# Transformer block with gated linear attention, softmax attention, squared-ReLU FFN, final norm

A Trainium2 kernel in Tile, and a series of changes to it. Each change is traced through the code, then its result is given.

The kernel writes its work as generator streams whose operations a `Plan` issues to PE, ACT, DVE, POOL and SP, with `take`/`give` counting banks and slots and `wait`/`fire` ordering streams. Projection and feed-forward products use a high and a low part of each operand and three matmuls, and both feed-forward layers are built from seven block products that share PSUM banks. `ffn` alternates two units of the first layer with one `ff2` chunk of the second, whose sums DVE adds to or subtracts from the residual tiles `x3`. In the last chunk `tail` finishes `x3[t, 1]`, gathers the mean square in `ssq[t]`, corrects a reciprocal square root and scales the rows by `fw`. Product 5 of that chunk puts the last 256 columns of row block 1 into a separate bank `f2V` of tag `"o"`.

## The inputs

The reference program's inputs, by name, type and shape:

~~~text
x: float32 [1, 512, 1024]
norm1_w: float32 [1, 1024]
w_in: float32 [1, 1024, 3088]
gla_w_a2: float32 [1, 16, 128]
gla_b_a: float32 [1, 128]
gla_norm_w: float32 [1, 256]
w_out: float32 [1, 1024, 1024]
norm2_w: float32 [1, 1024]
w_ff1: float32 [1, 1024, 4096]
w_ff2: float32 [1, 4096, 1024]
rel_bias: float32 [32, 12]
final_norm_w: float32 [1024]
~~~

## The kernel

This version passes the check below. Parts that the changes do not touch are left out, as marked.

~~~python
import math
from contextlib import ExitStack
import numpy as np
import concourse.bass as bass
import concourse.tile as tile
from concourse import mybir
from concourse._compat import with_exitstack
F32 = mybir.dt.float32
F32R = mybir.dt.float32r
I32 = mybir.dt.int32
AF = mybir.ActivationFunctionType
OP = mybir.AluOpType
AX = mybir.AxisListType
S = 512
D = 1024
KT = D // 128
NT = S // 128
NB = S // 128
EPS = 1e-6
BIG = 1e30
LEVELS = (64, 32, 16, 8, 4, 2, 1)
KBS = ((2,), (1, 3), (0,))
KO = (0, 1, 3, 4, 2, 5, 6, 7)
TAU = 1.0 / 16.0
LC, LT, LW, LN, WARM = 1.0, 0.5, 1.0, 0.0, 9
BIGS, SLOTS, WPAIRS, SCRATCH = 43, 22, 5, 2048
NC = 5
ZL, PL = 4.5, 3.2
XP = (0, 1, 2, 3, 4)
NH = 4
def part_name(ap):
    name = ap.tensor.name
    if name[:2] in ("xh", "xl"):
        return f"{name}:{ap.offset // 512 % 2}"
    if name[:2] in ("yh", "yl", "yr"):
        return f"{name}:{ap.offset // 128 % 2}"
    return name
class Op:
    def __init__(self, eng, method, args, kw):
        self.eng, self.method, self.args, self.kw = eng, method, args, kw
        self.out = args[0]
# ... lines 42 to 81 left out
    def __init__(self, name):
        self.name = name
    def __getattr__(self, method):
        return lambda *args, **kw: Op(self.name, method, args, kw)
class Any:
    def __init__(self, *ops, late=None):
        self.ops = ops
        self.late = late or {}
PE, ACT, DVE, POOL, SP = (Engine(n) for n in ("tensor", "scalar", "vector", "gpsimd", "sync"))
class Plan:
    LAT = 0.12
    def __init__(self, nc, resources):
        self.nc = nc
        self.part = dict(scalar=128, vector=128)
        self.clock = dict(tensor=0.0, scalar=0.0, vector=0.0, gpsimd=0.0, sync=0.0, dge=0.0, dma=0.0)
        self.ready = {}
        self.done = {}
        self.free = {k: [0.0] * n for k, n in resources.items()}
        self.streams = []
        self.now = 0.0
    def spawn(self, gen, prio=0):
        self.streams.append(dict(gen=gen, prio=prio, item=None, at=self.now, sent=None, n=len(self.streams)))
    def fire(self, key, t=None):
        self.done[key] = self.now if t is None else t
    def give(self, res):
        self.free[res].append(self.now)
    def start(self, op, at):
        shift = 0.12 * (op.eng in self.part and min(op.part, self.part[op.eng]) < 128)
        return max([self.clock[op.eng] + shift, at] + [self.ready.get(n, 0.0) for n in op.ins])
# ... lines 111 to 123 left out
    def best(self, st):
        def end(o):
            return self.start(o, st["at"]) + o.cost + st["item"].late.get(o.eng, 0.0)
        return min(st["item"].ops, key=end) if isinstance(st["item"], Any) else st["item"]
# ... lines 128 to 175 left out
def hybrid_block_kernel(ctx: ExitStack, tc: tile.TileContext, x0_d, xT_d, x_d, w0_d, wv_d, wqk_d, w1_d, w2_d,
                        ba_d, wa2_d, gw_d, nw2_d, fw_d, rb_d, oh_d, cst_d, lm_d, out_d):
    nc = tc.nc
    consts = ctx.enter_context(tc.tile_pool(name="consts", bufs=1))
    wp = ctx.enter_context(tc.tile_pool(name="wp", bufs=BIGS))
    sp = ctx.enter_context(tc.tile_pool(name="sp", bufs=1))
    dr = ctx.enter_context(tc.tile_pool(name="dr", bufs=1, space=bass.MemoryType.DRAM))
    ps = ctx.enter_context(tc.tile_pool(name="ps", bufs=2, space=bass.MemoryType.PSUM))
    ctx.enter_context(tc.manual_schedule())
    BANKS = dict(mm=2, s=2, pt=2, o=1, g=1)
# ... lines 186 to 188 left out
    def slot(name, dt=F32, shape=(128, 512)):
        return sp.tile(list(shape), dt, name=name, tag="slot", bufs=SLOTS)
    def big(name, dt=F32, shape=(128, 1024)):
        return wp.tile(list(shape), dt, name=name, tag="big", bufs=BIGS)
    def small(name, shape):
        return sp.tile(list(shape), F32, name=name, tag="small_" + "_".join(map(str, shape)), bufs=16 if shape[1] <= 2 else 8 if shape[1] == 4 else 3)
    def bank(tag, name):
        return ps.tile([128, 512], F32, name=name, tag=tag, bufs=BANKS[tag])
    def f32(ap):
        return ap.bitcast(F32)
    def copy(out, src):
        return Any(ACT.activation(out, src, AF.Copy), DVE.tensor_copy(out, src), late=dict(vector=late["copy"]))
    def tt(out, a, b, op, dve=None):
        return Any(DVE.tensor_tensor(out, a, b, op=op), POOL.tensor_tensor(out, a, b, op=op),
                   late=dict(vector=late["tt"] if dve is None else dve))
    nw = consts.tile([128, 2, KT], F32)
    cst = consts.tile([128, 260], F32)
# ... lines 206 to 209 left out
    rb = consts.tile([128, 128], F32R)
    rbx = consts.tile([128, 12], F32)
    bav = consts.tile([128, 1], F32)
    wa2 = consts.tile([128, 128], F32R)
    wax = consts.tile([128, 128], F32)
    gw = slot("gw", shape=(128, 256))
    ones = consts.tile([128, 128], F32R)
    eps = consts.tile([128, 1], F32)
    rstd = consts.tile([128, NT], F32)
    nrstd = consts.tile([128, NT], F32)
# ... lines 220 to 229 left out
    tab = dr.tile([12, 640], F32, name="tab")
    zr = [[consts.tile([128, 32], F32, name=f"{n}{i}") for n in ("rz", "rzt")] for i in range(2)]
# ... lines 232 to 240 left out
    def piece(key, src, n=1024):
        pieces.append((key, src, n))
# ... lines 243 to 280 left out
    def rest(key, lo, dram):
        yield POOL.dma_start(lo, dram, accum_op=OP.add)
        fire(("w", key))
    def give_w():
        give("w")
        give("big")
        give("big")
# ... lines 288 to 301 left out
    def paired(u):
        first = ((0, (0, 3)), (1, (0, 3)), (0, (5, 1)), (1, (1,)), (0, (2,)), (1, (2,)), (0, (4,)), (1, (4,)), (0, (6,)), (1, (5,)), (1, (6,)))
        return [(u + v, n) for v, ns in (((0, range(7)), (1, range(7))) if u else first) for n in ns]
    B1 = {}
    def fetch1():
        yield ("wait", ("x3", NT - 1, 1))
        quads_ = ((0, 0), (1, 0), (1, 1), (0, 1))
        for u, q in [(0, (0, 0)), (0, (0, 1)), (0, (1, 0)), (1, (0, 0)), (1, (0, 1)), (0, (1, 0, 1)), (1, (1, 0)), (1, (1, 1)), (0, (1, 1))] + [(u, q) for u in range(2, 8) for q in quads_]:
# ... lines 310 to 332 left out
    def added1(t, *sums):
        for q, n in sums:
            if n in (2, 4):
                yield ("wait", ("cut1", 0, {2: 1, 4: 0}[n]))
            yield POOL.dma_start(t, w1_d[0, q[0], q[1]], accum_op=OP.add)
            if n:
                B1[0][n] = t
                fire(("B1", 0, n))
    PLAIN = {0: (0, 0), 3: (0, 1), 6: (1, 1)}
    BYDMA = ((1, 0), (1, 3), (0, 6))
# ... lines 343 to 371 left out
    def cut1(u, n):
        yield ("wait", ("B1", u, n))
        yield from parts(("1", u, n), B1[u][n], dram=w1_d[u, PLAIN[n][0], PLAIN[n][1]] if (u, n) in BYDMA else None)
        fire(("cut1", u, n))
        for _ in range((0, 0, 1, 1, 1, 1, 1)[n] if u == 0 else (0, 0, 1, 0, 1, 2, 1)[n]):
            give("big")
        for _ in range((0, 0, 1, 1, 1, 1, 1)[n] if u == 0 else (0, 0, 0, 0, 1, 2, 1)[n]):
            give("raw1")
# ... lines 380 to 402 left out
    def sums2(c, ns):
        def added(ts, q):
            for ip in range(2):
                yield POOL.dma_start(ts[ip], w2_d[c, q[0], q[1], ip], accum_op=OP.add)
# ... lines 407 to 468 left out
    B = {}
    def products(c):
        if not c:
            return ((0, "X", True, ((0, 0, 1),)), (4, "W", True, ((1, 1, 1),)), (6, "W", False, ((1, 0, 1),)), (2, "X", False, ((1, 0, 1),)),
                    (3, "X", False, ((1, 1, 1),)), (1, "Y", True, ((0, 0, 1),)), (5, "X", False, ((0, 1, 1),)))
        m = ((0, "X", True, ((0, 0, 1),)), (4, "W", True, ((1, 1, -1),)), (1, "Y", True, ((0, 0, 1),)), (6, "W", False, ((1, 0, 1),)),
             (2, "X", False, ((1, 0, 1),)), (3, "X", False, ((1, 1, -1),)), (5, "X", False, ((0, 1, -1),)))
        return m if c == NC - 1 else m[:3] + m[4:] + m[3:4]
# ... lines 477 to 527 left out
    def newton(y, m, t):
        yield DVE.tensor_tensor(t, y, y, op=OP.mult)
        yield DVE.scalar_tensor_tensor(t, t, -0.5, m, op0=OP.mult, op1=OP.mult)
        yield DVE.scalar_tensor_tensor(y, t, 1.5, y, op0=OP.add, op1=OP.mult)
    def rsqrt(y, m, t):
        yield ACT.activation(y, m, AF.Ln)
        yield ACT.activation(y, y, AF.Exp, scale=-0.5)
        yield from newton(y, m, t)
    def load_small():
        yield ("wait", "zeros")
        for t, d in ((cst, cst_d[:, :260]), (masks, cst_d[:, 260:]), (rbx[:32], rb_d[:32]), (rb[64:67, :12], rb_d[32:]), (bav, ba_d), (wax[:16], wa2_d)):
            yield POOL.dma_start(t, d)
        for i in range(2):
            yield POOL.dma_start(oneh[i][:67], oh_d[:, i * 320:(i + 1) * 320])
        fire("consts")
        spawn(bias_table(oneh), 1)
        spawn(stacked(), 1)
        yield POOL.dma_start(lmask, lm_d)
        yield POOL.dma_start(gw, bass.AP(tensor=gw_d.tensor, offset=gw_d.offset, ap=[[0, 128], [1, 256]]))
# ... lines 547 to 581 left out
    def stacked():
        yield ACT.activation(rb[:32, :12], rbx[:32], AF.Copy)
        yield DVE.tensor_tensor(rb[32:64, :12], rbx[:32], f32(rb[:32, :12]), op=OP.subtract)
        yield ACT.activation(wa2[:16], wax[:16], AF.Copy)
        yield ACT.activation(wa2[32:48], wax[:16], AF.Copy)
        yield DVE.tensor_tensor(wa2[64:80], wax[:16], f32(wa2[:16]), op=OP.subtract)
        fire("stacked")
    def bias_table(oneh):
        yield ("wait", "b")
        for i in range(2):
            yield ("take", "go"[i])
            vt = bank("go"[i], "vt")
            yield PE.matmul(vt[:, :320], rb, oneh[i], start=True, stop=True)
            vals = slot("vals", shape=(12, 320))
            yield DVE.tensor_copy(vals, vt[:12, :320])
            give("go"[i])
            yield POOL.dma_start(tab[:, i * 320:(i + 1) * 320], vals)
        fire("tab")
# ... lines 600 to 604 left out
    G = []
    hs = [{} for _ in range(NC)]
    def halves(c, f):
        j, ip, i = f // 4, f // 2 % 2, f % 2
        if (j, ip) not in hs[c]:
            yield ("take", "big")
            hs[c][j, ip] = big("h", F32, (128, 2, 2, 256))
        return hs[c][j, ip][:, :, i]
    def split2(ap):
        return ap.rearrange("p (a b) -> p a b", a=2)
# ... lines 615 to 840 left out
    def attention(e):
        yield ("wait", "tab")
        yield ("wait", "attn")
        def table(p):
            t = slot("nb")
            return t, SP.dma_start(t, bass.AP(tensor=tab.tensor, offset=tab.offset + (2 * p + e) * 640, ap=[[1, 128], [1, 512]]))
        for p in range(6):
# ... lines 848 to 855 left out
            P = [A1[:, 384:512], A2[:, 0:256], A1[:, 0:384], A0[:, 0:512]]
# ... lines 857 to 899 left out
    def values():
        for ps_ in ((0, 1), (2, 3), (4, 5)):
# ... lines 902 to 914 left out
            for p, po in zip(ps_, pos):
# ... lines 916 to 923 left out
                for kbs in () if p in XP else KBS:
                    th = [st.pop(("th", p, e, kbs))[0] for e in range(2)]
                    n = 0
                    for kb in kbs:
                        w_ = slice(n, n + 512 - 128 * kb)
                        n = w_.stop
                        for e in range(2):
                            rows = slice(64 * e, 64 * e + 64)
                            o = (p - 2 if p > 1 else p) * 128 + 64 * e
                            v = vS[int(p > 1), kb][:, o:o + 64]
                            ops.append(PE.matmul(po[rows, 128 * kb:], v, th[e][:, w_], start=(kb == 2), stop=(kb == 0),
                                                 skip_group_check=True))
            yield ops
# ... lines 937 to 941 left out
    def softmax(P, s, nb, key, z):
        mn = small("mn", (128, 1))
        yield DVE.tensor_tensor_reduce(P, s, nb, 1.0, 3e38, OP.add, OP.min, mn)
        give("s")
        yield ACT.activation(P, P, AF.Exp, bias=mn, scale=-1.0, accum_out=z[:, key[2]:key[2] + 1])
        fire(key)
    def row_sums(p, e, z):
# ... lines 949 to 952 left out
        fire(("z", p, e))
        if ("z", p, 1 - e) not in plan.done:
            return
        yield DVE.transpose(turn, rz)
        t = dr.tile([8, 128], F32, name=f"zt{p}")
        for a in range(4):
            yield SP.dma_start(t[:, a * 32:a * 32 + 32], turn[a * 32:a * 32 + 8])
        rzb[p] = slot("rzb")
        for e in range(2):
            yield SP.dma_start(rzb[p][64 * e:64 * e + 64], bass.AP(tensor=t.tensor, offset=t.offset + 512 * e, ap=[[0, 64], [1, 512]]))
        fire(("rz", p))
    def moved(p, e, P):
# ... lines 965 to 970 left out
        for qb, dst in ((3, tv[:, :, :4]), (2, tv[:, :, 4:7]), (1, t2v[:, :, 2 * e:2 * e + 2]), (0, tv[:, :, 7:])):
            yield ("wait", (p, e, qb))
            yield DVE.transpose(dst, P[qb].rearrange("p (b k j) -> p k b j", k=4, j=32))
        both = ("turned", p) in plan.done
        fire(("turned", p))
        d = dr.tile([128, 1024], F32, name=f"turn{2 * p + e}")
        yield SP.dma_start(d, t)
        give("big")
        if both:
            d2 = dr.tile([128, 512], F32, name=f"turn{12 + p}")
            yield SP.dma_start(d2, t2)
            fire(("sent", p))
        yield from back(th, d)
# ... lines 984 to 986 left out
    def back(dst, d):
        n = d.shape[1]
        for k in range(4):
            yield POOL.dma_start(dst[k * 32:k * 32 + 32].rearrange("p (a c) -> p a c", a=4),
                                 bass.AP(tensor=d.tensor, offset=d.offset + k * (n // 4), ap=[[n, 32], [32 * n, 4], [1, n // 4]]))
    def turned(pt, n, off, kbs, key):
        if kbs == (2,):
            th = slot("th")
        else:
            th = st["th", *key][:, 512 * (kbs == (0,)):]
        yield Any(ACT.activation(th[:, :n], pt[:, :n], AF.Copy), DVE.tensor_copy(th[:, :n], pt[:, :n]),
                  late=dict(vector=late["copy"]))
        give("pt")
        st["th", *key, kbs] = (th, off)
        fire(("th", *key, kbs))
    def dense(acc, w, ah, al, first, last, ks=range(8), cols=slice(0, 512), k0=0):
        wh, wl = w
        ks = list(ks)
        for i, k in enumerate(ks):
            w_ = slice((k0 + i) * 128, (k0 + i + 1) * 128)
            yield [PE.matmul(acc, ww[:, w_], xx[:, cols], start=(first and i + j == 0),
                             stop=(last and i == len(ks) - 1 and j == 2))
                   for j, (ww, xx) in enumerate(((wh, ah[k]), (wh, al[k]), (wl, ah[k])))]
    def v_out(g, t, acc):
        n = 512 if g else 256
        v = vS[g, t] = vT[(g, t - t % 2) if g else (0, 0)][:, t % (2 if g else 4)]
        yield ACT.activation(v, acc[:, :n], AF.Copy, scale=rstd[:, t:t + 1])
        fire(("v", g, t))
        if not g:
            sg, rg = (x[:, t % 2] for x in gates[t // 2])
            yield ACT.activation(rg, acc[:, n:], AF.Copy, scale=nrstd[:, t:t + 1])
        give("mm")
        if g:
# ... lines 1020 to 1025 left out
    def v_proj(g):
# ... lines 1027 to 1029 left out
        for c in range(4):
            yield ("wait", ("w", ("v", g, c)))
            hl.append(loaded.pop(("v", g, c)))
        for t in range(NT):
            yield ("take", "mm")
            acc = bank("mm", "vps")
            ts = slice(t * 128, (t + 1) * 128)
            for k in range(KT):
                wh, wl = hl[k // 2]
                w_ = slice((k % 2) * 512, (k % 2) * 512 + 512)
                yield [PE.matmul(acc, xx[:, ts], ww[:, w_], start=(k + j == 0), stop=(k == 7 and j == 2))
                       for j, (xx, ww) in enumerate(((xh[k], wh), (xl[k], wh), (xh[k], wl)))]
                if t == NT - 1 and k % 2:
                    give_w()
# ... lines 1044 to 1094 left out
    for _ in range(3):
        plan.free["big"].pop()
    def qk_proj(p):
        for i, out in enumerate((q_out, k_out)):
            yield ("wait", ("w", ("qk", p, i)))
            yield ("take", "mm")
            acc = bank("mm", "qkps")
            yield from dense(acc, loaded.pop(("qk", p, i)), xh, xl, True, True)
            give_w()
            spawn(out(p, acc), 0.5)
    gates = []
    def gate(i):
# ... lines 1107 to 1109 left out
        y, d = (slot(x, shape=(128, 2, 256)) for x in ("y", "d"))
        yield ACT.activation(sg, sg, AF.Exp)
        yield ACT.activation(y, sg, AF.Ln, bias=1.0)
        yield ACT.activation(y, y, AF.Exp, scale=-1.0)
        yield [DVE.scalar_tensor_tensor(d, sg, 1.0, y, op0=OP.add, op1=OP.mult),
               DVE.scalar_tensor_tensor(d, d, -2.0, y, op0=OP.add, op1=OP.mult),
               DVE.tensor_tensor(rg, d, rg, op=OP.mult)]
        G.append(rg.rearrange("p t c -> p (t c)"))
        if i:
            fire("G")
    x3 = {}
    yq = {}
    ssq = {}
    def square_sum(t, half):
        q = small("ssq", (128, 1))
        yield ACT.activation(slot("junk"), x3[t, half], AF.Square, accum_out=q)
        if t in ssq:
            yield DVE.scalar_tensor_tensor(ssq[t], q, 1.0 / D, ssq[t], op0=OP.mult, op1=OP.add)
            fire(("ssq", t))
        else:
            ssq[t] = small("m", (128, 1))
            yield DVE.tensor_scalar(ssq[t], q, 1.0 / D, EPS, op0=OP.mult, op1=OP.add)
    def inv_rms(t):
        yield ("wait", ("ssq", t))
        plan.done.pop(("ssq", t))
        m = ssq.pop(t)
        y, tmp = (small(x, (128, 1)) for x in ("y", "tmp"))
        yield ACT.activation(y, m, AF.Ln)
        yield ACT.activation(y, y, AF.Exp, scale=-0.5)
        yield DVE.scalar_tensor_tensor(tmp, y, m, y, op0=OP.mult, op1=OP.mult)
        yield DVE.scalar_tensor_tensor(y, tmp, -3.0, y, op0=OP.add, op1=OP.mult)
        st["inv", t] = y
    def x2_out(t, half):
        both = t in ssq
        yield from square_sum(t, half)
        if both:
            yield from inv_rms(t)
            y = st.pop(("inv", t))
            yield ("wait", "nw2")
            y0 = [slot("y0") for _ in range(2)]
            yield [DVE.scalar_tensor_tensor(y0[hf], x3[t, hf], y, st["nw2"][:, hf * 512:hf * 512 + 512], op0=OP.mult, op1=OP.mult)
                   for hf in range(2)]
            scaled.append(t)
            if len(scaled) == NT:
                give("big")
            for hf in range(2):
                spawn(y_out(t, hf, y0[hf]), 0)
    def load_nw():
        yield ("wait", ("values", 4))
        yield ("take", "big")
        st["nw2"] = t = big("nw2")
        yield SP.dma_start(t, bass.AP(tensor=nw2_d.tensor, offset=nw2_d.offset, ap=[[0, 128], [1, 1024]]))
        yield ACT.activation(t, t, AF.Copy, scale=-0.5)
        fire("nw2")
    scaled = []
    def y_out(t, half, y0):
        r = (("pt", "pt"), ("o", "g"))[t % 2][half]
        yield ("take", r)
        pt = bank(r, "yps")
        yield [PE.transpose(pt[:, i * 128:(i + 1) * 128], y0[:, i * 128:(i + 1) * 128], ident) for i in range(4)]
        src = pt.rearrange("p (k c) -> p k c", k=4)
        yield ("wait", ("yq", half, t // 2))
        *split_, raw = (x[:, :, t % 2 * 128:t % 2 * 128 + 128] for x in yq[half, t // 2])
        if split_:
            hi, lo = split_
            if half == t // 2:
                yield ACT.activation(hi, src, AF.Copy)
                yield DVE.tensor_tensor(lo, src, f32(hi), op=OP.subtract)
            else:
                yield ACT.activation(hi, src, AF.Copy, scale=-1.0)
                yield DVE.scalar_tensor_tensor(lo, src, -1.0, f32(hi), op0=OP.mult, op1=OP.subtract)
            fire(("y", t, half))
        yield ACT.activation(raw, src, AF.Copy)
        give(r)
        fire(("yr", t, half))
    def y_tiles():
        yield ("wait", ("values", 4))
        for j in (1, 0):
            for kh in range(2):
                kinds = (("yh", F32R), ("yl", F32R), ("yr", F32))[2 * (kh == j == 0):]
                for _ in kinds:
                    yield ("take", "big")
                yq[kh, j] = [big(n, d, (128, 4, 256)) for n, d in kinds]
                fire(("yq", kh, j))
    U = {}
    def y_sums():
        def split(n, src):
            yield ("take", "big")
            yield ("take", "big")
            hi, lo = big("Uh", F32R, (128, 4, 256)), big("Ul", F32R, (128, 4, 256))
            yield ACT.activation(hi, src, AF.Copy)
            yield DVE.tensor_tensor(lo, src, f32(hi), op=OP.subtract)
            U[n] = (hi, lo)
            fire(("U", n))
        def whole(n, half, j):
            for t in (2 * j, 2 * j + 1):
                yield ("wait", ("y", t, half))
            U[n] = yq[half, j][:2]
            fire(("U", n))
# ... lines 1209 to 1232 left out
    def square(h, key):
        yield Any(ACT.activation(h, h, AF.Square), DVE.tensor_tensor(h, h, h, op=OP.mult), late=dict(vector=1.0))
        fire(("hq", *key))
    def a_parts(c):
        def new(name, dt=F32):
            return slot(name, dt, (128, 2, 256))
        def split(n, src, sign=1):
            for ip in range(2):
                yield ("take", "part")
                hi, lo = new("Ah", F32R), new("Al", F32R)
                if sign > 0:
                    yield ACT.activation(hi, src[ip], AF.Copy)
                    yield DVE.tensor_tensor(lo, src[ip], f32(hi), op=OP.subtract)
                else:
                    yield ACT.activation(hi, src[ip], AF.Copy, scale=-1.0)
                    yield DVE.scalar_tensor_tensor(lo, src[ip], -1.0, f32(hi), op0=OP.mult, op1=OP.subtract)
                A[c, n, ip] = (hi, lo)
                fire(("A", c, n, ip))
        def quad(j, half):
            return [hs[c][j, ip][:, half] for ip in range(2)]
        def made(name, a, b, op):
            yield ("take", "big")
            d = big(name, F32, (128, 2, 2, 256))
            d = [d[:, ip] for ip in range(2)]
            for ip in range(2):
                yield DVE.tensor_tensor(d[ip], a[ip], b[ip], op=op)
            return d
        def ready(j, half):
            for ip in range(2):
                if c:
                    yield ("wait", ("hq", c, j, ip, half))
                else:
                    for i in range(2):
                        yield ("wait", ("h", 0, 4 * j + 2 * ip + i))
        def urgent(o):
            if c == NC - 1:
                yield ("prio", 1.4 + o)
        def give_h():
            give("big")
            give("big")
# ... lines 1273 to 1319 left out
    A = {}
    def tag(c, b):
        return (dict(X="mm", Y="s", W="s") if not c else dict(X="s", Y="mm", W="pt") if c < NC - 1 else dict(X="s", Y="pt", W="mm"))[b]
    def add(c, i, q, accs, cols=(slice(0, 512),)):
        n, b_, _, targets = products(c)[i]
        for blk, half, sign in targets:
            t = 2 * blk + q
            if not c:
                yield ("wait", ("x3", t, half))
            if c == NC - 1 and n != 5:
                yield ("prio", 1.3 + i + 2 * (n == 4))
            for acc, cs in zip(accs, cols):
                a, x = acc[:, :cs.stop - cs.start], x3[t, half][:, cs]
                yield DVE.tensor_tensor(x, a, x, op=OP.add) if sign > 0 else DVE.tensor_tensor(x, x, a, op=OP.subtract)
            if c in (0, NC - 1) and not any((blk, half) == g[:2] for p in products(c)[i + 1:] for g in p[3]):
                if not c:
                    spawn(x2_out(t, half), 0)
                else:
                    spawn(square_sum(t, half), 0)
                    spawn(weighted(t, half), 9)
        if not any(p[1] == b_ and not p[2] for p in products(c)[i + 1:]):
            give(tag(c, b_))
        fire(("add", c, b_, q))
    def tail(bk):
        ys = {}
        def total(t, acc, cs=slice(0, 512)):
            yield DVE.tensor_tensor(x3[t, 1][:, cs], x3[t, 1][:, cs], acc, op=OP.subtract)
        def squares(t, cs=slice(0, 512)):
            q = st["q", t] = small("ssq", (128, 1))
            yield ACT.activation(slot("junk")[:, cs], x3[t, 1][:, cs], AF.Square, accum_out=q)
        def mean(t):
            yield DVE.scalar_tensor_tensor(ssq[t], st.pop(("q", t)), 1.0 / D, ssq[t], op0=OP.mult, op1=OP.add)
        def estimate(t):
            ys[t] = y = small("y", (128, 1))
            yield ACT.activation(y, ssq[t], AF.Ln)
            yield ACT.activation(y, y, AF.Exp, scale=-0.5)
        def root(t):
            y, tmp = ys[t], small("tmp", (128, 1))
            yield DVE.scalar_tensor_tensor(tmp, y, ssq[t], y, op0=OP.mult, op1=OP.mult)
            yield DVE.scalar_tensor_tensor(y, tmp, -3.0, y, op0=OP.add, op1=OP.mult)
        def rows(t):
            return slice(t * 128, (t + 1) * 128)
        def second(t, cs=slice(0, 512)):
            n, fs = cs.stop - cs.start, slice(512 + cs.start, 512 + cs.stop)
            of = slot("of")[:, :n]
            yield DVE.scalar_tensor_tensor(of, x3[t, 1][:, cs], ys[t], fw[:, fs], op0=OP.mult, op1=OP.mult)
            yield SP.dma_start(out_d[rows(t), fs], of)
        def first_half(t, eng, dma=SP):
            xw = st.pop(("xw", t))
            yield (ACT.activation(xw, xw, AF.Copy, scale=ys[t]) if eng is ACT else
                   DVE.tensor_scalar(xw, xw, ys[t], None, op0=OP.mult))
            yield dma.dma_start(out_d[rows(t), :512], xw)
        c, one, two = NC - 1, slice(0, 256), slice(256, 512)
        yield ("wait", ("sum", c, 3, 0, 0))
        X = [bk["X", q][0] for q in range(2)]
        yield from total(2, X[0])
        fire(("add", c, "X", 0))
        yield from squares(2)
        yield from mean(2)
        yield from estimate(2)
        yield from root(2)
        yield ("wait", ("sum", c, 3, 1, 0))
        yield from total(3, X[1])
        yield from total(1, X[1][:, two], two)
        fire(("add", c, "X", 1))
        yield from second(2)
        yield ("wait", ("xw", 2))
        yield from first_half(2, ACT)
        yield from squares(3)
        yield from mean(3)
        yield from estimate(3)
        yield ("wait", ("sum", c, 5, 0, 0))
        yield from total(0, X[0])
        yield from squares(0)
        yield from root(3)
        yield from second(3)
        yield from mean(0)
        yield ("wait", ("sum", c, 5, 1, 0))
        yield from total(1, X[1][:, one], one)
        yield from estimate(0)
        yield ("wait", ("xw", 3))
        yield from first_half(3, DVE)
        yield from squares(1, one)
        yield from root(0)
        yield from mean(1)
        yield ("wait", ("xw", 0))
        yield from first_half(0, ACT)
        yield ("wait", ("sum", c, 5, 1, 1))
        yield from total(1, bk["X", 1][1][:, one], two)
        m, sq = small("m", (128, 1)), x3[1, 1][:, two]
        yield DVE.tensor_tensor_reduce(slot("junk")[:, two], sq, sq, 1.0 / D, ssq[1], OP.mult, OP.add, m)
        ssq[1] = m
        yield from estimate(1)
        yield from second(0)
        yield from root(1)
        yield from second(1, one)
        yield ("wait", ("xw", 1))
        yield from first_half(1, ACT, ACT)
        yield from second(1, two)
    def weighted(t, half):
        yield ("wait", "fw")
        yield ("wait", ("w", ("2", NC - 1, 5, 1)))
        if "last w" not in st:
            st["last w"] = small("lw", (128, 1))
            yield POOL.tensor_copy(st["last w"], f32(loaded["2", NC - 1, 5, 1][1][:, :1]))
        st["xw", t] = xw = slot("xw")
        yield POOL.tensor_tensor(xw, x3[t, half], fw[:, half * 512:half * 512 + 512], op=OP.mult)
        fire(("xw", t))
    fw = None
    def load_fw():
        nonlocal fw
        yield ("wait", ("cut2", NC - 1, 1))
        yield ("take", "big")
        fw = big("fw")
        yield SP.dma_start(fw, bass.AP(tensor=fw_d.tensor, offset=fw_d.offset, ap=[[0, 128], [1, 1024]]))
        yield ACT.activation(fw, fw, AF.Copy, scale=-0.5)
        fire("fw")
    def ffn():
        def tag1(u, b_):
            return dict(V="mm", W="o", X="g")[b_] if u > 1 else dict(V=("s", "mm"), W="og", X=("s", "mm"), Z="s")[b_][u]
        def unit_out(u, n, bk, kept):
            c, j = u // 2 + 1, u % 2
            def total(ip, half, acc, part, r):
                if (j, ip) not in hs[c]:
                    yield ("take", "big")
                    hs[c][j, ip] = big("h", F32, (128, 2, 2, 256))
                h = hs[c][j, ip][:, half].rearrange("p a b -> p (a b)")
                if part is None:
                    yield ACT.activation(h, acc, AF.Relu)
                else:
                    yield DVE.tensor_tensor(h, acc, part, op=OP.add if ip or not half else OP.subtract)
                if r:
                    give(r)
                else:
                    fire(("uy", u, n))
                if part is not None:
                    yield ACT.activation(h, h, AF.Relu, scale=1.0 if ip or half else -1.0)
                yield from square(h, (c, j, ip, half))
            if n == 5 and not u:
                return
            if n < 3:
                t = kept[n] = slot("up")
                yield ACT.activation(t, bk["Z" if n == 1 and not u else "VWV"[n]], AF.Copy)
                fire(("uy", u, n))
                if not u and n == 1:
                    give(tag1(u, "Z"))
                if not u and n == 2:
                    yield ("wait", ("uy", u, 1))
                    yield DVE.tensor_tensor(t, t, kept[1], op=OP.add)
                    yield from total(0, 0, bk["W"], t, tag1(u, "W"))
            elif n == 3:
                yield ("wait", ("uy", u, 0))
                yield from total(0, 1, bk["X"], kept[0], tag1(u, "X"))
            elif n == 4:
                yield from total(1, 0, bk["V"], kept[1], None)
            elif n == 5:
                yield from total(0, 0, bk["W"], kept[2], tag1(u, "W"))
            else:
                yield from total(1, 1, bk["V"], None, tag1(u, "V"))
        def units(u):
            bks, kepts = ({u: {}, u + 1: {}} for _ in range(2))
            for u, n in paired(u):
                bk, kept = bks[u], kepts[u]
                b_, new, after = (("V", True, None), ("W", True, None), ("V", False, 0), ("X", True, None),
                                  ("V", False, 2), ("W", False, 1), ("V", False, 4))[n]
                if not u and b_ == "W":
                    b_, new, after = ("W" if n == 5 else "Z"), True, None
                yield ("wait", ("w", ("1", u, n)))
                yield ("wait", ("U", n))
                if new:
                    r = tag1(u, b_)
                    yield ("take", r)
                    bk[b_] = bank(r, "f1" + b_)
                if after is not None:
                    yield ("wait", ("uy", u, after))
                wh, wl = loaded["1", u, n]
                uh, ul = U[n]
                for i in range(2):
                    for k in range(4):
                        w_ = slice(k * 256 + i * 128, k * 256 + i * 128 + 128)
                        yield [PE.matmul(bk[b_][:, i * 256:i * 256 + 256], ww[:, w_], xx[:, k], start=(new and i + k + m == 0),
                                         stop=(k == 3 and m == 2), skip_group_check=True)
                               for m, (ww, xx) in enumerate(((wh, uh), (wh, ul), (wl, uh)))]
                give_w()
                spawn(unit_out(u, n, bk, kept), 1)
        for u in range(0, 8, 2):
            spawn(a_parts(u // 2 + 1), 2)
            yield from units(u)
            if u == 6:
                for _ in range(6):
                    give("part")
            yield from ff2(u // 2 + 1)
    def ff2(c):
            bk = {}
            if c == NC - 1:
                spawn(tail(bk), -3)
            for o, (n, b_, new, _) in enumerate(products(c)):
                for q in range(2):
                    if new:
                        yield ("take", tag(c, b_))
                        bk[b_, q] = [bank(tag(c, b_), "f2" + b_)]
                end = c == NC - 1 and n in (2, 3, 5)
                if end and n == 5:
                    yield ("take", "o")
                    bk[b_, 1].append(bank("o", "f2V"))
                halves = (slice(0, 256), slice(256, 512))
                one = (slice(0, 512),)
                cut_ = {q: halves if len(bk[b_, q]) == 2 else one for q in range(2)}
                steps = [(ip, i, q, (j,)) for q in range(2) for j in range(len(cut_[q])) for ip in range(2) for i in range(2)] if end or not c or n in (2, 3, 5) else [
                    (ip, i, q, range(len(cut_[q]))) for ip in range(2) for i in range(2) for q in range(2)]
                seen = {}
                for ip, i, q, js in steps:
                    yield ("wait", ("A", c, n, ip))
                    yield ("wait", ("w", ("2", c, n, ip)))
                    ah, al = A[c, n, ip]
                    wh, wl = loaded["2", c, n, ip]
                    ts = slice(q * 128, q * 128 + 128)
                    m = seen[q, js[0]] = seen.get((q, js[0]), -1) + 1
                    if not new and m + js[0] == 0:
                        yield ("wait", ("add", c, b_, q))
                        plan.done.pop(("add", c, b_, q))
                    for h_ in js:
                        cs = cut_[q][h_]
                        ws = slice(i * 512 + cs.start, i * 512 + cs.stop)
                        yield [PE.matmul(bk[b_, q][h_][:, :cs.stop - cs.start], aa[:, i, ts], ww[:, ws], start=((new or h_ == 1) and m + j == 0),
                                         stop=(m == 3 and j == 2), skip_group_check=True)
                               for j, (aa, ww) in enumerate(((ah, wh), (al, wh), (ah, wl)))]
                    if i == 1 and q == 1 and js[-1] == len(cut_[q]) - 1:
                        if not c and n == 5:
                            give("big")
                            give("big")
                        else:
                            give_w()
                        give("part")
                    if m == 3 and c == NC - 1 and n in (3, 5):
                        fire(("sum", c, n, q, js[0]))
                    elif m == 3:
                        spawn(add(c, o, q, [bk[b_, q][h_] for h_ in js], [cut_[q][h_] for h_ in js]), -1 if end else 1 if c else 0)
    def main():
        yield from first()
        yield from v_proj(0)
        for p in range(6):
            yield from qk_proj(p)
        yield from v_proj(1)
        yield from ff2(0)
        yield from ffn()
# ... lines 1566 to 1578 left out
    for half in range(2):
        for t in range(NT):
            piece(("x3", t, half), x_d[t * 128:(t + 1) * 128, half * 512:half * 512 + 512])
    def first_x():
        for i, cs in enumerate((slice(0, 272), slice(272, 528))):
            yield SP.dma_start(x0n[:, cs], x0_d[:, cs])
            fire(("x", 0, i))
    def norm_weights():
        yield ("wait", ("x", 0, 0))
        yield DVE.tensor_copy(nw.rearrange("p a b -> p (a b)"), x0n[:, 256:272])
        fire("nw")
    def zeros():
        for z in (f32(rb), f32(wa2), f32(oneh[0]), f32(oneh[1]), alr, f32(alT)):
            yield POOL.memset(z, 0.0)
        for i in range(3):
            for e in range(2):
                yield POOL.memset(f32(klz[i][e][64 - 64 * e:128 - 64 * e]), 0.0)
        fire("zeros")
    def start():
# ... lines 1598 to 1603 left out
        nc.scalar.preload_act_table_set("natural_log_exp_and_others")
        plan.clock["scalar"] += 1.3
        yield DVE.memset(f32(ones), 1.0)
        yield DVE.memset(eps, EPS)
        for t, _ in zr:
            yield POOL.memset(t, 0.0)
        yield ("take", "mm")
        warm = bank("mm", "warm")
        for _ in range(WARM):
            yield PE.matmul(warm[:, :128], f32(ones), f32(ones), start=True, stop=True)
        give("mm")
    spawn(start(), -2)
# ... lines 1616 to 1636 left out
    spawn(values(), 0)
    plan.run()
def _bucket(n):
    n = np.maximum(n, 0)
    logv = np.log(np.maximum(n, 1).astype(np.float32) / 16).astype(np.float32) / np.float32(math.log(2048 / 16))
    large = np.minimum(16 + (logv * np.float32(16)).astype(np.int32), 31)
    return np.where(n < 16, n, large)
# ... lines 1644 to 1669 left out
def kernel(x, norm1_w, w_in, gla_w_a2, gla_b_a, gla_norm_w, w_out, norm2_w, w_ff1, w_ff2, rel_bias, final_norm_w):
# ... lines 1671 to 1676 left out
    wi = w_in[0]
    aq, ak, av, bq, bk, bv, br, ba, cq, ck, cv = np.split(
        wi, [384, 768, 1152, 1280, 1408, 1664, 1920, 1936, 2320, 2704], axis=1)
    def kt(w):
        return w.reshape(w.shape[0] // 128, 128, w.shape[1])
    w0 = kt(np.concatenate([bv, ba, bq, bk], axis=1))
    wv = np.stack([kt(np.concatenate(v, axis=1)).reshape(4, 2, 128, 512).transpose(0, 2, 1, 3).reshape(4, 128, 1024)
                   for v in ((av[:, :256], br), (av[:, 256:], cv))])
    def cols(w):
        m = w.shape[1] // 128
        return w.reshape(-1, 128, m, 128).transpose(2, 1, 0, 3)
    q_ = np.concatenate([cols(aq), cols(cq)])
    k_ = np.concatenate([cols(ak), cols(ck)])
    wqk = np.stack([q_, k_], axis=1).reshape(12, 128, 1024)
    wo = w_out[0].reshape(8, 128, 1024)[list(KO)].reshape(1024, 1024)
    w1 = w_ff1[0].reshape(2, 4, 128, 8, 2, 256).transpose(3, 4, 0, 2, 1, 5).reshape(8, 2, 2, 128, 1024)
# ... lines 1693 to 1695 left out
    ins = dict(x0=np.concatenate([xT[0, :, :256], nw.reshape(128, 16), xT[0, :, 256:]], axis=1), xT=xT[1:], x=x[0], w0=w0, wv=wv, wqk=wqk, w1=w1, w2=w2,
               ba=gla_b_a.reshape(128, 1), wa2=gla_w_a2[0], gw=gla_norm_w.reshape(1, 256), nw2=norm2_w.reshape(1, 1024), fw=final_norm_w.reshape(1, 1024),
               rb=np.concatenate([rel_bias, ind]), oh=oh, cst=cst, lm=lm)
    nc = _bacc.Bacc("TRN2", target_bir_lowering=False, num_devices=1, dynamic_dma_scratch_size=SCRATCH)
    arrays, args = {}, []
    for name, arr in ins.items():
        arr = np.ascontiguousarray(arr)
        arrays[f"in_{name}"] = arr
        args.append(nc.dram_tensor(f"in_{name}", arr.shape, mybir.dt.from_np(arr.dtype), kind="ExternalInput").ap())
    args.append(nc.dram_tensor("out_0", (512, 1024), F32, kind="ExternalOutput").ap())
# ... lines 1706 to 1710 left out
~~~

## The check

Each version is built for the chip and then run in the instruction-level simulator with its race detector on. The run must end, and the outputs must be finite and agree with the reference within bounds. A version can fail by a data race (a PSUM bank conflict among them), a semaphore race, a deadlock, NaN or inf, wrong values, a read of memory that it has not written, or a refusal by the build. The simulator fills memory that was never written with NaN and refuses most reads of bytes that still belong to an earlier tile. Tile gives a tile its slot at its first write; tiles of one tag take their slots in the order in which the code first writes them, while other ready work may be reordered; a deadlock over slots is found when the kernel is built.

## Change 1, to the kernel above

This one passes the check and is taken as given; some later changes start from it.

~~~diff
--- before.py
+++ after.py
@@ -1351,23 +1351,26 @@
             yield DVE.scalar_tensor_tensor(ssq[t], st.pop(("q", t)), 1.0 / D, ssq[t], op0=OP.mult, op1=OP.add)
         def estimate(t):
             ys[t] = y = small("y", (128, 1))
-            yield ACT.activation(y, ssq[t], AF.Ln)
-            yield ACT.activation(y, y, AF.Exp, scale=-0.5)
+            yield ACT.activation(y, ssq[t], AF.Abs_reciprocal_sqrt)
         def root(t):
             y, tmp = ys[t], small("tmp", (128, 1))
             yield DVE.scalar_tensor_tensor(tmp, y, ssq[t], y, op0=OP.mult, op1=OP.mult)
             yield DVE.scalar_tensor_tensor(y, tmp, -3.0, y, op0=OP.add, op1=OP.mult)
         def rows(t):
             return slice(t * 128, (t + 1) * 128)
-        def second(t, cs=slice(0, 512)):
+        def second(t, cs=slice(0, 512), src=None):
             n, fs = cs.stop - cs.start, slice(512 + cs.start, 512 + cs.stop)
             of = slot("of")[:, :n]
-            yield DVE.scalar_tensor_tensor(of, x3[t, 1][:, cs], ys[t], fw[:, fs], op0=OP.mult, op1=OP.mult)
+            x_, f_ = (x3[t, 1][:, cs], fw[:, fs]) if src is None else (src, st["fwn"])
+            yield DVE.scalar_tensor_tensor(of, x_, ys[t], f_, op0=OP.mult, op1=OP.mult)
             yield SP.dma_start(out_d[rows(t), fs], of)
+        def product(t):
+            st["z", t] = z = slot("xw")
+            yield POOL.tensor_tensor(z, x3[t, 1], fw[:, 512:], op=OP.mult)
         def first_half(t, eng, dma=SP):
             xw = st.pop(("xw", t))
             yield (ACT.activation(xw, xw, AF.Copy, scale=ys[t]) if eng is ACT else
-                   DVE.tensor_scalar(xw, xw, ys[t], None, op0=OP.mult))
+                   eng.tensor_scalar(xw, xw, ys[t], None, op0=OP.mult))
             yield dma.dma_start(out_d[rows(t), :512], xw)
         c, one, two = NC - 1, slice(0, 256), slice(256, 512)
         yield ("wait", ("sum", c, 3, 0, 0))
@@ -1382,6 +1385,10 @@
         yield from total(3, X[1])
         yield from total(1, X[1][:, two], two)
         fire(("add", c, "X", 1))
+        yield ("wait", "f2V")
+        V = bk["X", 1][1][:, one]
+        yield ACT.activation(V, x3[1, 1][:, two], AF.Copy, scale=-1.0)
+        fire("seeded")
         yield from second(2)
         yield ("wait", ("xw", 2))
         yield from first_half(2, ACT)
@@ -1398,24 +1405,26 @@
         yield from total(1, X[1][:, one], one)
         yield from estimate(0)
         yield ("wait", ("xw", 3))
+        yield from squares(1, one)
+        yield from product(0)
+        yield from root(0)
         yield from first_half(3, DVE)
-        yield from squares(1, one)
-        yield from root(0)
         yield from mean(1)
+        yield ("wait", ("sum", c, 5, 1, 1))
+        q = small("ssq", (128, 1))
+        yield ACT.activation(slot("junk")[:, one], V, AF.Square, scale=D ** -0.5, accum_out=q)
         yield ("wait", ("xw", 0))
         yield from first_half(0, ACT)
-        yield ("wait", ("sum", c, 5, 1, 1))
-        yield from total(1, bk["X", 1][1][:, one], two)
-        m, sq = small("m", (128, 1)), x3[1, 1][:, two]
-        yield DVE.tensor_tensor_reduce(slot("junk")[:, two], sq, sq, 1.0 / D, ssq[1], OP.mult, OP.add, m)
-        ssq[1] = m
+        yield DVE.tensor_tensor(ssq[1], q, ssq[1], op=OP.add)
         yield from estimate(1)
-        yield from second(0)
         yield from root(1)
-        yield from second(1, one)
+        yield from second(1, two, V)
+        z = st.pop(("z", 0))
+        yield ACT.activation(z, z, AF.Copy, scale=ys[0])
+        yield SP.dma_start(out_d[rows(0), 512:], z)
         yield ("wait", ("xw", 1))
         yield from first_half(1, ACT, ACT)
-        yield from second(1, two)
+        yield from second(1, one)
     def weighted(t, half):
         yield ("wait", "fw")
         yield ("wait", ("w", ("2", NC - 1, 5, 1)))
@@ -1433,6 +1442,8 @@
         fw = big("fw")
         yield SP.dma_start(fw, bass.AP(tensor=fw_d.tensor, offset=fw_d.offset, ap=[[0, 128], [1, 1024]]))
         yield ACT.activation(fw, fw, AF.Copy, scale=-0.5)
+        st["fwn"] = slot("fwn")[:, :256]
+        yield ACT.activation(st["fwn"], fw[:, 768:], AF.Copy, scale=-1.0)
         fire("fw")
     def ffn():
         def tag1(u, b_):
@@ -1522,6 +1533,7 @@
                 if end and n == 5:
                     yield ("take", "o")
                     bk[b_, 1].append(bank("o", "f2V"))
+                    fire("f2V")
                 halves = (slice(0, 256), slice(256, 512))
                 one = (slice(0, 512),)
                 cut_ = {q: halves if len(bk[b_, q]) == 2 else one for q in range(2)}
@@ -1541,7 +1553,7 @@
                     for h_ in js:
                         cs = cut_[q][h_]
                         ws = slice(i * 512 + cs.start, i * 512 + cs.stop)
-                        yield [PE.matmul(bk[b_, q][h_][:, :cs.stop - cs.start], aa[:, i, ts], ww[:, ws], start=((new or h_ == 1) and m + j == 0),
+                        yield [PE.matmul(bk[b_, q][h_][:, :cs.stop - cs.start], aa[:, i, ts], ww[:, ws], start=(new and m + j == 0),
                                          stop=(m == 3 and j == 2), skip_group_check=True)
                                for j, (aa, ww) in enumerate(((ah, wh), (al, wh), (ah, wl)))]
                     if i == 1 and q == 1 and js[-1] == len(cut_[q]) - 1:
~~~

## Change 2, on top of change 1

This one passes the check and is taken as given; a later change starts from it.

~~~diff
--- before.py
+++ after.py
@@ -1160,6 +1160,8 @@
         st["nw2"] = t = big("nw2")
         yield SP.dma_start(t, bass.AP(tensor=nw2_d.tensor, offset=nw2_d.offset, ap=[[0, 128], [1, 1024]]))
         yield ACT.activation(t, t, AF.Copy, scale=-0.5)
+        nc.scalar.preload_act_table_set("abs_reciprocal_sqrt_and_small")
+        plan.clock["scalar"] += 1.3
         fire("nw2")
     scaled = []
     def y_out(t, half, y0):
@@ -1328,6 +1330,11 @@
                 yield ("wait", ("x3", t, half))
             if c == NC - 1 and n != 5:
                 yield ("prio", 1.3 + i + 2 * (n == 4))
+            if c and n == 0:
+                yield ("take", tag(c, "Y"))
+                bks[c]["Y", q] = [bank(tag(c, "Y"), "f2Y")]
+                yield ACT.activation(bks[c]["Y", q][0], accs[0], AF.Copy)
+                continue
             for acc, cs in zip(accs, cols):
                 a, x = acc[:, :cs.stop - cs.start], x3[t, half][:, cs]
                 yield DVE.tensor_tensor(x, a, x, op=OP.add) if sign > 0 else DVE.tensor_tensor(x, x, a, op=OP.subtract)
@@ -1364,9 +1371,6 @@
             x_, f_ = (x3[t, 1][:, cs], fw[:, fs]) if src is None else (src, st["fwn"])
             yield DVE.scalar_tensor_tensor(of, x_, ys[t], f_, op0=OP.mult, op1=OP.mult)
             yield SP.dma_start(out_d[rows(t), fs], of)
-        def product(t):
-            st["z", t] = z = slot("xw")
-            yield POOL.tensor_tensor(z, x3[t, 1], fw[:, 512:], op=OP.mult)
         def first_half(t, eng, dma=SP):
             xw = st.pop(("xw", t))
             yield (ACT.activation(xw, xw, AF.Copy, scale=ys[t]) if eng is ACT else
@@ -1385,43 +1389,40 @@
         yield from total(3, X[1])
         yield from total(1, X[1][:, two], two)
         fire(("add", c, "X", 1))
+        yield from squares(3)
         yield ("wait", "f2V")
         V = bk["X", 1][1][:, one]
         yield ACT.activation(V, x3[1, 1][:, two], AF.Copy, scale=-1.0)
         fire("seeded")
         yield from second(2)
+        yield from mean(3)
+        yield from estimate(3)
         yield ("wait", ("xw", 2))
         yield from first_half(2, ACT)
-        yield from squares(3)
-        yield from mean(3)
-        yield from estimate(3)
         yield ("wait", ("sum", c, 5, 0, 0))
         yield from total(0, X[0])
         yield from squares(0)
         yield from root(3)
         yield from second(3)
         yield from mean(0)
+        yield from estimate(0)
         yield ("wait", ("sum", c, 5, 1, 0))
         yield from total(1, X[1][:, one], one)
-        yield from estimate(0)
+        yield from squares(1, one)
         yield ("wait", ("xw", 3))
-        yield from squares(1, one)
-        yield from product(0)
+        yield from first_half(3, DVE)
         yield from root(0)
-        yield from first_half(3, DVE)
+        yield from second(0)
         yield from mean(1)
         yield ("wait", ("sum", c, 5, 1, 1))
         q = small("ssq", (128, 1))
         yield ACT.activation(slot("junk")[:, one], V, AF.Square, scale=D ** -0.5, accum_out=q)
-        yield ("wait", ("xw", 0))
-        yield from first_half(0, ACT)
         yield DVE.tensor_tensor(ssq[1], q, ssq[1], op=OP.add)
         yield from estimate(1)
         yield from root(1)
         yield from second(1, two, V)
-        z = st.pop(("z", 0))
-        yield ACT.activation(z, z, AF.Copy, scale=ys[0])
-        yield SP.dma_start(out_d[rows(0), 512:], z)
+        yield ("wait", ("xw", 0))
+        yield from first_half(0, ACT)
         yield ("wait", ("xw", 1))
         yield from first_half(1, ACT, ACT)
         yield from second(1, one)
@@ -1468,6 +1469,12 @@
                 yield from square(h, (c, j, ip, half))
             if n == 5 and not u:
                 return
+            if n == 0 and u > 1:
+                yield ("take", tag1(u, "X"))
+                bk["X"] = bank(tag1(u, "X"), "f1X")
+                yield ACT.activation(bk["X"], bk["V"], AF.Copy, scale=-1.0)
+                fire(("uy", u, n))
+                return
             if n < 3:
                 t = kept[n] = slot("up")
                 yield ACT.activation(t, bk["Z" if n == 1 and not u else "VWV"[n]], AF.Copy)
@@ -1480,7 +1487,7 @@
                     yield from total(0, 0, bk["W"], t, tag1(u, "W"))
             elif n == 3:
                 yield ("wait", ("uy", u, 0))
-                yield from total(0, 1, bk["X"], kept[0], tag1(u, "X"))
+                yield from total(0, 1, bk["X"], kept.get(0), tag1(u, "X"))
             elif n == 4:
                 yield from total(1, 0, bk["V"], kept[1], None)
             elif n == 5:
@@ -1497,6 +1504,8 @@
                     b_, new, after = ("W" if n == 5 else "Z"), True, None
                 yield ("wait", ("w", ("1", u, n)))
                 yield ("wait", ("U", n))
+                if n == 3 and u > 1:
+                    new, after = False, 0
                 if new:
                     r = tag1(u, b_)
                     yield ("take", r)
@@ -1520,11 +1529,14 @@
                 for _ in range(6):
                     give("part")
             yield from ff2(u // 2 + 1)
+    bks = {}
     def ff2(c):
-            bk = {}
+            bk = bks[c] = {}
             if c == NC - 1:
                 spawn(tail(bk), -3)
             for o, (n, b_, new, _) in enumerate(products(c)):
+                if c and n == 1:
+                    new = False
                 for q in range(2):
                     if new:
                         yield ("take", tag(c, b_))
@@ -1548,8 +1560,12 @@
                     ts = slice(q * 128, q * 128 + 128)
                     m = seen[q, js[0]] = seen.get((q, js[0]), -1) + 1
                     if not new and m + js[0] == 0:
-                        yield ("wait", ("add", c, b_, q))
-                        plan.done.pop(("add", c, b_, q))
+                        k_ = ("add", c, "X" if n == 1 else b_, q)
+                        yield ("wait", k_)
+                        if n != 1:
+                            plan.done.pop(k_)
+                    if js[0] == 1 and m == 0:
+                        yield ("wait", "seeded")
                     for h_ in js:
                         cs = cut_[q][h_]
                         ws = slice(i * 512 + cs.start, i * 512 + cs.stop)
~~~

## Change 3, on top of change 1

~~~diff
--- before.py
+++ after.py
@@ -1550,6 +1550,8 @@
                     if not new and m + js[0] == 0:
                         yield ("wait", ("add", c, b_, q))
                         plan.done.pop(("add", c, b_, q))
+                    if js[0] == 1 and m == 0:
+                        yield ("wait", "seeded")
                     for h_ in js:
                         cs = cut_[q][h_]
                         ws = slice(i * 512 + cs.start, i * 512 + cs.stop)
~~~

The change makes the matmul stream of `ff2` wait for `"seeded"` before the first matmul into the second `f2V` bank. Two things are to be checked: whether `tail` reaches `fire("seeded")` without needing any matmul behind that wait, and whether the columns of `V` have their written-bits set so that the first matmul adds to the seed.

Only product 5 of the last chunk has two entries in `cut_[1]`, so `js[0] == 1 and m == 0` is true once. Before `fire("seeded")`, `tail` waits on `("sum", c, 3, 0, 0)`, `("sum", c, 3, 1, 0)` and `"f2V"`. The sums fire in product 3, which precedes product 5, and `"f2V"` fires right after the bank is appended, before any step of product 5. That product's earlier steps wait on `("add", c, "X", 0)` and `("add", c, "X", 1)`, both fired by `tail` ahead of the seed. No circle exists, and the seed is issued before the first matmul into `V`.

Tag `"o"` has one bank, held last by `f1W` of unit 7. Its first matmul carries `start`, and the loops over `i` write 256 columns each on 128 partitions, which sets the bits of all 512. The Trainium skill, page "PSUM — Partial Sum Buffer", states that ScalarE writes neither set nor clear them. The copy makes columns 0 to 255 `f2V`'s own, `new` is False, and the twelve matmuls add to it. `V` becomes P - x, and the negated `fwn` restores the sign.

Verdict: it passes the check.

Result: the version passed the check.

## Change 4, on top of change 3

~~~diff
--- before.py
+++ after.py
@@ -1405,26 +1405,24 @@
         yield from total(1, X[1][:, one], one)
         yield from estimate(0)
         yield ("wait", ("xw", 3))
+        yield from first_half(3, DVE)
         yield from squares(1, one)
-        yield from product(0)
         yield from root(0)
-        yield from first_half(3, DVE)
         yield from mean(1)
-        yield ("wait", ("sum", c, 5, 1, 1))
-        q = small("ssq", (128, 1))
-        yield ACT.activation(slot("junk")[:, one], V, AF.Square, scale=D ** -0.5, accum_out=q)
         yield ("wait", ("xw", 0))
         yield from first_half(0, ACT)
-        yield DVE.tensor_tensor(ssq[1], q, ssq[1], op=OP.add)
+        yield ("wait", ("sum", c, 5, 1, 1))
+        yield from total(1, bk["X", 1][1][:, one], two)
+        m, sq = small("m", (128, 1)), x3[1, 1][:, two]
+        yield DVE.tensor_tensor_reduce(slot("junk")[:, two], sq, sq, 1.0 / D, ssq[1], OP.mult, OP.add, m)
+        ssq[1] = m
         yield from estimate(1)
+        yield from second(0)
         yield from root(1)
-        yield from second(1, two, V)
-        z = st.pop(("z", 0))
-        yield ACT.activation(z, z, AF.Copy, scale=ys[0])
-        yield SP.dma_start(out_d[rows(0), 512:], z)
+        yield from second(1, one)
         yield ("wait", ("xw", 1))
         yield from first_half(1, ACT, ACT)
-        yield from second(1, one)
+        yield from second(1, two)
     def weighted(t, half):
         yield ("wait", "fw")
         yield ("wait", ("w", ("2", NC - 1, 5, 1)))
~~~

The change returns the end of `tail` to subtracting the `f2V` bank from `x3[1, 1]` through `total`, with the square sum on DVE and row block 0 written by `second(0)`. Two things are to be checked: whether the bank that `total` reads holds only the matmul products, and whether `ssq[1]` gathers every column of row block 1 once before `estimate(1)`.

`tail` still issues `ACT.activation(V, x3[1, 1][:, two], AF.Copy, scale=-1.0)`, and `ff2` still holds the first matmul into that bank behind `"seeded"`. Its flag is `start=(new and m + j == 0)` with `new` False, and `f1W` of unit 7 left the bits of all 512 columns set, so the twelve matmuls add to the seed. With x for `x3[1, 1][:, two]` and P for product 5, the bank holds P - x. `total(1, bk["X", 1][1][:, one], two)` then forms x - (P - x) = 2x - P, where x - P is meant.

`square_sum` puts 512 columns and `EPS` into `ssq[1]`, `mean(1)` adds the 256 of `squares(1, one)`, and `tensor_tensor_reduce` starts from `ssq[1]` and adds the last 256. That is 1024 columns, each once, before `estimate(1)`.

The last 256, however, are squares of 2x - P. `ys[1]` is wrong for all of rows 128 to 255, and `second(1, two)` writes the doubled x into columns 768 to 1023.

Verdict: it gives wrong values.

Result: the version gave wrong values.

~~~text
output 0 (1, 512, 1024): relative error 1.925e-01 (under 2e-2 is asked for); farthest at (0, 251, 985): 42.162601470947266 for 21.926700592041016
~~~

## Change 5, on top of change 1

~~~diff
--- before.py
+++ after.py
@@ -1134,8 +1134,7 @@
         plan.done.pop(("ssq", t))
         m = ssq.pop(t)
         y, tmp = (small(x, (128, 1)) for x in ("y", "tmp"))
-        yield ACT.activation(y, m, AF.Ln)
-        yield ACT.activation(y, y, AF.Exp, scale=-0.5)
+        yield ACT.activation(y, m, AF.Abs_reciprocal_sqrt)
         yield DVE.scalar_tensor_tensor(tmp, y, m, y, op0=OP.mult, op1=OP.mult)
         yield DVE.scalar_tensor_tensor(y, tmp, -3.0, y, op0=OP.add, op1=OP.mult)
         st["inv", t] = y
@@ -1160,6 +1159,8 @@
         st["nw2"] = t = big("nw2")
         yield SP.dma_start(t, bass.AP(tensor=nw2_d.tensor, offset=nw2_d.offset, ap=[[0, 128], [1, 1024]]))
         yield ACT.activation(t, t, AF.Copy, scale=-0.5)
+        nc.scalar.preload_act_table_set("abs_reciprocal_sqrt_and_small")
+        plan.clock["scalar"] += 1.3
         fire("nw2")
     scaled = []
     def y_out(t, half, y0):
@@ -1553,7 +1554,7 @@
                     for h_ in js:
                         cs = cut_[q][h_]
                         ws = slice(i * 512 + cs.start, i * 512 + cs.stop)
-                        yield [PE.matmul(bk[b_, q][h_][:, :cs.stop - cs.start], aa[:, i, ts], ww[:, ws], start=(new and m + j == 0),
+                        yield [PE.matmul(bk[b_, q][h_][:, :cs.stop - cs.start], aa[:, i, ts], ww[:, ws], start=((new or h_ == 1) and m + j == 0),
                                          stop=(m == 3 and j == 2), skip_group_check=True)
                                for j, (aa, ww) in enumerate(((ah, wh), (al, wh), (ah, wl)))]
                     if i == 1 and q == 1 and js[-1] == len(cut_[q]) - 1:
~~~

The change moves `inv_rms` to `Abs_reciprocal_sqrt`, preloads a matching table set in `load_nw`, and sets `start` on the first matmul into the second `f2V` bank. Two things are to be checked: whether the activations issued around the preload find their functions in the active set, and whether `V` still contains the seeded `x3[1, 1]` columns when the tail squares and scales it.

`start` preloads `"natural_log_exp_and_others"`, and `load_nw` issues the second preload between its ACT copy and `fire("nw2")`. No printed line orders the `Abs_reciprocal_sqrt` of `inv_rms` against that preload. The build puts a table load before every activation that needs one, so each reads its own function's table, and the first place holds.

At product 5 the first matmul into the second bank has `h_` 1, `m` 0 and `j` 0, so `start` is True. It clears the written-bits and overwrites all 256 columns of `V`. `tail` seeds the same columns with -x, x being `x3[1, 1][:, two]`, and the matmuls' gate `("add", c, "X", 1)` is fired before that seed. With the seed first, the flagged matmul erases it and `V` ends as the product P. With the seed after that matmul, the copy erases part or all of P.

Neither order yields P - x, which the `Square` with `accum_out=q` and `second(1, two, V)` both take `V` to be. Columns 768 to 1023 of rows 128 to 255 come out wrong, and `ys[1]` with them.

Verdict: it gives wrong values.

Result: the version gave wrong values.

~~~text
output 0 (1, 512, 1024): relative error 2.802e-01 (under 2e-2 is asked for); farthest at (0, 207, 902): 3.1201038360595703 for -35.270206451416016
~~~

## Change 6, to the kernel above

~~~diff
--- before.py
+++ after.py
@@ -1541,7 +1541,7 @@
                     for h_ in js:
                         cs = cut_[q][h_]
                         ws = slice(i * 512 + cs.start, i * 512 + cs.stop)
-                        yield [PE.matmul(bk[b_, q][h_][:, :cs.stop - cs.start], aa[:, i, ts], ww[:, ws], start=((new or h_ == 1) and m + j == 0),
+                        yield [PE.matmul(bk[b_, q][h_][:, :cs.stop - cs.start], aa[:, i, ts], ww[:, ws], start=(new and m + j == 0),
                                          stop=(m == 3 and j == 2), skip_group_check=True)
                                for j, (aa, ww) in enumerate(((ah, wh), (al, wh), (ah, wl)))]
                     if i == 1 and q == 1 and js[-1] == len(cut_[q]) - 1:
~~~

The change drops the `h_ == 1` term from `start`, so the first matmul into the second `f2V` bank no longer carries the flag. Two things are to be checked: whether that matmul overwrites what earlier users left in the bank of tag `"o"`, and whether `total(1, bk["X", 1][1][:, one], two)` subtracts only the sum of its own group.

Tag `"o"` has one bank. Its last holder before the final `ff2` is `f1W` of unit 7, whose first matmul carries `start` and whose loops over `i` write 2 × 256 columns, so all 512 columns have their written-bits set. `bank("o", "f2V")` makes the new tile, and no instruction writes it before product 5's steps. Its first access is the matmul at `q` 1, `h_` 1, `m` 0 and `j` 0. `new` is False there, so `start` is False. A matmul without the flag adds where the bit is set, which means it reads the old contents. Those bytes still belong to `f1W`, because `f2V` has no earlier write that would make them its own, and the simulator refuses that read.

`total(1, bk["X", 1][1][:, one], two)` comes later, after all twelve matmuls. On a chip it would subtract the leftover of `f1W` together with product 5 from `x3[1, 1][:, two]`, so the numbers would be wrong there as well. The stop comes first, at the accumulating matmul.

Verdict: it reads memory that it has not written, or goes out of bounds.

Result: the version read memory that it had not written, or went out of bounds.

~~~text
RuntimeError: Attempt to read data for psum tensor f2V_6067 (id: 181) accessed memory that's potentially conflicting with
  - f1W_5556 (line 196, id: 173)
~~~

## Change 7, on top of change 2

~~~diff
--- before.py
+++ after.py
@@ -1134,8 +1134,7 @@
         plan.done.pop(("ssq", t))
         m = ssq.pop(t)
         y, tmp = (small(x, (128, 1)) for x in ("y", "tmp"))
-        yield ACT.activation(y, m, AF.Ln)
-        yield ACT.activation(y, y, AF.Exp, scale=-0.5)
+        yield ACT.activation(y, m, AF.Abs_reciprocal_sqrt)
         yield DVE.scalar_tensor_tensor(tmp, y, m, y, op0=OP.mult, op1=OP.mult)
         yield DVE.scalar_tensor_tensor(y, tmp, -3.0, y, op0=OP.add, op1=OP.mult)
         st["inv", t] = y
@@ -1405,27 +1404,28 @@
         yield from root(3)
         yield from second(3)
         yield from mean(0)
-        yield from estimate(0)
         yield ("wait", ("sum", c, 5, 1, 0))
         yield from total(1, X[1][:, one], one)
-        yield from squares(1, one)
+        yield from estimate(0)
         yield ("wait", ("xw", 3))
         yield from first_half(3, DVE)
+        yield from squares(1, one)
         yield from root(0)
-        yield from second(0)
         yield from mean(1)
-        yield ("wait", ("sum", c, 5, 1, 1))
-        q = small("ssq", (128, 1))
-        yield ACT.activation(slot("junk")[:, one], V, AF.Square, scale=D ** -0.5, accum_out=q)
-        yield DVE.tensor_tensor(ssq[1], q, ssq[1], op=OP.add)
-        yield from estimate(1)
-        yield from root(1)
-        yield from second(1, two, V)
         yield ("wait", ("xw", 0))
         yield from first_half(0, ACT)
+        yield ("wait", ("sum", c, 5, 1, 1))
+        yield from total(1, bk["X", 1][1][:, one], two)
+        m, sq = small("m", (128, 1)), x3[1, 1][:, two]
+        yield DVE.tensor_tensor_reduce(slot("junk")[:, two], sq, sq, 1.0 / D, ssq[1], OP.mult, OP.add, m)
+        ssq[1] = m
+        yield from estimate(1)
+        yield from second(0)
+        yield from root(1)
+        yield from second(1, one)
         yield ("wait", ("xw", 1))
         yield from first_half(1, ACT, ACT)
-        yield from second(1, one)
+        yield from second(1, two)
     def weighted(t, half):
         yield ("wait", "fw")
         yield ("wait", ("w", ("2", NC - 1, 5, 1)))
@@ -1443,8 +1443,6 @@
         fw = big("fw")
         yield SP.dma_start(fw, bass.AP(tensor=fw_d.tensor, offset=fw_d.offset, ap=[[0, 128], [1, 1024]]))
         yield ACT.activation(fw, fw, AF.Copy, scale=-0.5)
-        st["fwn"] = slot("fwn")[:, :256]
-        yield ACT.activation(st["fwn"], fw[:, 768:], AF.Copy, scale=-1.0)
         fire("fw")
     def ffn():
         def tag1(u, b_):
~~~

The change moves `inv_rms` to `Abs_reciprocal_sqrt`, removes `fwn`, and returns the tail's end to subtracting the `f2V` bank from `x3[1, 1]` with `total`. Two things are to be checked: whether no remaining call needs `st["fwn"]`, and whether the `f2V` bank read by `total` contains the matmul products alone, so that `x3[1, 1][:, two]` enters the result once.

`second` picks its operands with `if src is None else (src, st["fwn"])`, so `st["fwn"]` is looked up only when `src` is given. The remaining calls are `second(2)`, `second(3)`, `second(0)`, `second(1, one)` and `second(1, two)`, all without `src`. They read `x3` and `fw`, and the removed tile is not missed.

`tail` still copies -x, with x for `x3[1, 1][:, two]`, into `V` and fires `"seeded"`, for which the first matmul into that bank waits. Its flag is `start=(new and m + j == 0)`, and `new` is False at product 5. `f1W` of unit 7, the previous holder of tag `"o"`, wrote 2 × 256 columns and left every bit set, so the matmuls add and the bank holds P - x, with P the product.

`total(1, bk["X", 1][1][:, one], two)` subtracts that bank from x and leaves 2x - P, so x enters twice. `tensor_tensor_reduce` squares these values into `ssq[1]`. Rows 128 to 255 get a wrong `ys[1]`, and columns 768 to 1023 also carry the extra x.

Verdict: it gives wrong values.

Result: the version gave wrong values.

~~~text
output 0 (1, 512, 1024): relative error 1.925e-01 (under 2e-2 is asked for); farthest at (0, 251, 985): 42.16260528564453 for 21.926700592041016
~~~
